# A change to a kernel

A Trainium2 kernel in raw Bass. Each change is traced through the code before it is run; then its result is given, and at the end why.

## The inputs

From the reference program:

~~~python
D_MODEL = 1024
BATCH = 1
SEQ = 2048
DEPTH = 1
DEC_BATCH = 8
DEC_SEQ = 16
PAST_LEN = 1024
CHUNK = 64
WINDOW = 128
WINDOW_CHUNKS = WINDOW // CHUNK
HEAD_DIM = 64
N_Q_HEADS = 8
N_KV_HEADS = 2
GROUP = N_Q_HEADS // N_KV_HEADS
ATTN_WIDTH = N_Q_HEADS * HEAD_DIM
KV_WIDTH = N_KV_HEADS * HEAD_DIM
CONV_CH = 512
CONV_K = 31
FFN_K = 3
D_FF = 2816
N_BUCKETS = 32
MAX_DISTANCE = 128
RMS_EPS = 1e-6
LN_EPS = 1e-5
NEG = -1e30
IN_SIZES = (ATTN_WIDTH, KV_WIDTH, KV_WIDTH, CONV_CH, CONV_CH, D_MODEL, D_MODEL)
IN_WIDTH = sum(IN_SIZES)
IN_SPLITS = tuple(int(s) for s in np.cumsum(IN_SIZES)[:-1])
kernel_name = "hybrid_swa_conformer_convffn_stream_step"
_drawn_inputs = setup_inputs
def setup_inputs(seed: int = 0) -> dict:
    key = jax.random.key(seed)
    ks = iter(jax.random.split(key, 40))
    f32 = jnp.float32
    def nrm(shape, scale):
        return jax.random.normal(next(ks), shape, f32) * scale
    def gain(shape):
        return 1.0 + nrm(shape, 0.05)
    L = DEPTH
    return {
        "x_prompt": nrm((BATCH, SEQ, D_MODEL), 1.0),
        "x_sample": nrm((DEC_BATCH, DEC_SEQ, D_MODEL), 1.0),
        "cache_k": nrm((L, DEC_BATCH, WINDOW, N_KV_HEADS, HEAD_DIM), 1.0),
        "cache_v": nrm((L, DEC_BATCH, WINDOW, N_KV_HEADS, HEAD_DIM), 1.0),
        "cache_conv": nrm((L, DEC_BATCH, CONV_K - 1, CONV_CH), 0.5),
        "cache_ffn": nrm((L, DEC_BATCH, FFN_K - 1, D_FF), 1.0),
        "c_prompt": nrm((BATCH, D_MODEL), 1.0),
        "c_sample": nrm((DEC_BATCH, D_MODEL), 1.0),
        "rel_table": nrm((N_BUCKETS, N_Q_HEADS), 0.5),
        "w_ada": nrm((L, D_MODEL, 6 * D_MODEL), 0.5 * D_MODEL ** -0.5),
        "b_ada": nrm((L, 6 * D_MODEL), 0.02),
        "g_pre_mix": gain((L, D_MODEL)),
        "g_post_mix": gain((L, D_MODEL)),
        "g_pre_ffn": gain((L, D_MODEL)),
        "g_post_ffn": gain((L, D_MODEL)),
        "w_in": nrm((L, D_MODEL, IN_WIDTH), D_MODEL ** -0.5),
        "sinks": nrm((L, N_Q_HEADS), 1.0),
        "w_o_attn": nrm((L, ATTN_WIDTH, D_MODEL), ATTN_WIDTH ** -0.5),
        "conv_w": nrm((L, CONV_K, CONV_CH), CONV_K ** -0.5),
        "conv_b": nrm((L, CONV_CH), 0.02),
        "ln_g": gain((L, CONV_CH)),
        "ln_b": nrm((L, CONV_CH), 0.02),
        "w_pw": nrm((L, CONV_CH, D_MODEL), CONV_CH ** -0.5),
        "w_out": nrm((L, D_MODEL, D_MODEL), D_MODEL ** -0.5),
        "w_gate": nrm((L, D_MODEL, D_FF), D_MODEL ** -0.5),
        "w_up": nrm((L, D_MODEL, D_FF), D_MODEL ** -0.5),
        "ffn_conv_w": nrm((L, FFN_K, D_FF), FFN_K ** -0.5),
        "ffn_conv_b": nrm((L, D_FF), 0.02),
        "w_down": nrm((L, D_FF, D_MODEL), D_FF ** -0.5),
    }
def setup_inputs(seed=0):
    import zlib
    import numpy as np
    out = dict(_drawn_inputs(seed))
    spreads = {}
    factors = {'g_post_mix': 3.793,
     'g_post_ffn': 4.095,
     'sinks': 8.0,
     'conv_b': 5.339,
     'ln_g': 3.453,
     'ln_b': 8.0,
     'ffn_conv_b': 8.0}
    for name, (base, spread) in spreads.items():
        noise = np.random.default_rng([zlib.crc32(name.encode()), seed]).standard_normal(out[name].shape)
        drawn = base * np.exp(spread * noise) if base else spread * noise
        out[name] = __import__('jax').numpy.asarray(drawn.astype(out[name].dtype))
    for name, factor in factors.items():
        out[name] = (out[name] * factor).astype(out[name].dtype)
    return out
~~~

## The kernel

This version passes the check below. Parts that the changes do not touch are left out, as marked.

~~~python
from contextlib import ExitStack, contextmanager
import numpy as np
import concourse.bass as bass
from concourse import mybir
ALU = mybir.AluOpType
ACT = mybir.ActivationFunctionType
AX = mybir.AxisListType
F32 = mybir.dt.float32
F16 = mybir.dt.float16
P = 128
D = 1024
KD = D // P
CHUNK = 64
HD = 64
CT = 4
TAPS = 31
FT = 22
FTAPS = 3
STREAMS = 8
SQ = 16
SKEYS = CHUNK + SQ
NVEC = 1 + STREAMS
# ... lines 23 to 25 left out
WSCALE = 64.0
UNSCALE = 1.0 / WSCALE
PROMPT = (704, 704, 640)
SAMPLE = (0, 0, STREAMS * SQ)
BLOCK = (352, 352, 384)
GROUPS = 3
T = 768
# ... lines 33 to 36 left out
U_IN, U_MIX, U_OUT, U_UP, U_DOWN, UNITS = 0, 30, 38, 46, 90, 106
KMAX = 11
T_IN, T_MIX, T_OUT, T_UP, T_DOWN, TILES = 0, 30, 46, 54, 98, 106
S_IN, S_MIX, S_OUT, S_UP, S_DOWN, STEPS = 0, 30, 46, 54, 98, 114
# ... lines 41 to 51 left out
SUM = events("pre", "mean", "var", "post", "ffn", "end")
# ... lines 53 to 55 left out
def steps_done(g, step, b=1):
    return 2 * (g * STEPS + step) + b + 1
def read_done(g, tile, parity, b):
    return g * TILES + tile + b + 1 - parity
def pieces(g, b):
    lo, hi = b * BLOCK[g], (b + 1) * BLOCK[g]
    if SAMPLE[g] and b == 1:
        return [(lo, PROMPT[g] - lo, False), (PROMPT[g], SAMPLE[g], True)]
    return [(lo, hi - lo, False)]
def streaming_layer(nc, x, w8, w11, w_ada, b_ada, cond, gains, rel, onehot, headmask, identity, sinks, sinks_s,
# ... lines 66 to 68 left out
    with ExitStack() as ctx:
# ... lines 70 to 73 left out
        def sem(name):
            return ctx.enter_context(nc.semaphore(name))
        main = bank("main", [P, 4, 512])
        ps_score = bank("ps_score", [P, 2, 512])
        ps_av = bank("ps_av", [P, 512])
        ps_pt = bank("ps_pt", [P, 512])
# ... lines 80 to 82 left out
        shared = sb("shared", [P, 18432])
        gates = shared[:, 0:16 * T].rearrange("p (m t) -> p m t", m=16)
        q = shared[:, 16 * T:20 * T].rearrange("p (m t) -> p m t", m=4)
        att = shared[:, 20 * T:24 * T].bitcast(F16).rearrange("p (s m t) -> p s m t", s=2, m=4)
# ... lines 87 to 90 left out
        dw = xres_words[:, 0:CT * T].rearrange("p (c t) -> p c t", c=CT)
# ... lines 92 to 101 left out
        yc = yc_words[:, :].bitcast(F16).rearrange("p (s c t) -> p s c t", s=2, c=CT)
# ... lines 103 to 106 left out
        kk = sb("kk", [P, CHUNK + T])
        vv = sb("vv", [P, CHUNK + T])
        glu = sb("glu", [P, CT, TAPS - 1 + 704])
        glu_s = sb("glu_s", [P, CT, STREAMS, TAPS - 1 + SQ])
        ks = sb("ks", [P, STREAMS, SKEYS])
        vw = sb("vw", [P, STREAMS, SKEYS])
# ... lines 113 to 115 left out
        newt, acc, acc_next = (small[:, n, :] for n in (0, 2, 4))
# ... lines 117 to 125 left out
        ident = sb("ident", [P, P])
        ones = sb("ones", [P, P])
        silu_c = sb("silu_c", [P, KD, NVEC])
# ... lines 129 to 143 left out
        cond_sb = shared[:, 0:KD * NVEC].rearrange("p (k n) -> p k n", k=KD)
        tanh_c = shared[:, 256:256 + KD * NVEC].rearrange("p (k n) -> p k n", k=KD)
# ... lines 146 to 151 stand in the diff
        first_in = sem("first_in")
        consts_in = sem("consts_in")
        x_in = [sem(f"x_in{b}") for b in range(2)]
        ada_in = [sem(f"ada_in{s}") for s in range(4)]
        w_in = [sem(f"w_in{s}") for s in range(2)]
        stored = sem("stored")
        w_hi = sem("w_hi")
        w_lo = sem("w_lo")
# ... lines 160 to 165 stand in the diff
        sq_ready = sem("sq_ready")
        out_sq = sem("out_sq")
# ... lines 168 to 171 left out
        ss_acc = sem("ss_acc")
        ss_mm = sem("ss_mm")
# ... lines 174 to 192 left out
        att_ready = sem("att_ready")
        centred = sem("centred")
# ... lines 195 to 198 left out
        yc_ready = sem("yc_ready")
# ... lines 200 to 206 left out
        dve_own = sem("dve_own")
        dve_conv = sem("dve_conv")
        act_own = sem("act_own")
        block = ctx.enter_context(nc.Block())
        class Own:
# ... lines 212 to 218 left out
            def link(self, ins):
                self.mark(ins)
                self.wait()
            @contextmanager
            def loop(self, lo, hi, steps):
                at = self.n
                with self.eng.Fori(lo, hi) as i:
                    self.extra = (i - lo) * steps
                    yield i
                assert self.n - at == steps, (self.n - at, steps)
                self.extra = 0
                self.n = at + steps * (hi - lo)
        firsts = [(cond_sb, cond), (rel_sb, rel), (oh_sb, onehot), (ident[:, :], identity)]
        consts = [(gain_sb[:, :, :], gains), (bada_sb[:, :], b_ada), (mask_sb[:, :], headmask), (sink_sb[:, :], sinks),
                  (sink_s_sb[:, :], sinks_s), (convw_sb[:, :, :], conv_w), (convb_sb[:, :], conv_b),
                  (lng_sb[:, :], ln_g), (lnb_sb[:, :], ln_b), (fw_sb[:, :, :], fconv_w), (fb_sb[:, :], fconv_b),
                  (ks[:, :, 0:CHUNK], k_hist), (vw[:, :, 0:CHUNK], v_hist),
                  (ffn_hist_sb[:, :, :, :], ffn_hist)] + [
                  (glu_s[:, c, :, 0:TAPS - 1], conv_hist[:, c, :, :]) for c in range(CT)]
        CONSTS = 16 * len(consts)
# ... lines 239 to 245 stand in the diff
            sp.dma_start(y[:, :, START[g] + c0:START[g] + c1], xres[:, :, c0:c1]).then_inc(stored, 16)
        def apply_steps(g, index):
# ... lines 248 to 252 left out
        def paired(g, step, unit, b):
            return steps_done(g, step - 1) + 2 * b + unit + 1
# ... lines 255 to 257 left out
        def _(sp):
            for dst, src in firsts:
                sp.dma_start(dst, src).then_inc(first_in, 16)
            def load_x(g, b, again=False):
                c = slice(b * BLOCK[g], (b + 1) * BLOCK[g])
                src = x[:, :, START[g] + c.start:START[g] + c.stop]
                dst = xres[:, :, c] if again else scratch[b][:, :, 0:BLOCK[g]]
                sp.dma_start(dst, src).then_inc(x_in[b], 16)
# ... lines 266 to 270 left out
            for dst, src in consts:
                sp.dma_start(dst, src).then_inc(consts_in, 16)
            for n in range(ADA_PAIRS):
                if n >= 4:
                    sp.wait_ge(ada_mm, n - 3)
                sp.dma_start(ada_raw[:, 2 * (n % 4):2 * (n % 4) + 2, :, :],
                             w_ada[2 * n:2 * n + 2, :, :, :].rearrange("u p k n -> p u k n"))\
                  .then_inc(ada_in[n % 4], 16)
# ... lines 279 to 286 stand in the diff
                        sp.wait_ge(ada_mm, ADA_PAIRS + 4 * (i - LATE_PAIR - 1) + s + 1)
                    sp.dma_start(ada_late[s], w_ada[bass.ds(2 * KD + 4 * (i - LATE_PAIR) + s, 1), :, :, :]
                                 .rearrange("u p k n -> p (u k) n")).then_inc(ada_in[s], 16)
            for g in range(GROUPS):
                if g > 0:
                    for s in range(2):
                        sp.wait_ge(w_lo, g * UNITS + s - 1)
                        unit8(s, s)
                    sp.wait_ge(mm, 2 * g * STEPS)
# ... lines 296 to 299 left out
                def units8(lo, hi, late=False):
                    with sp.Fori(lo, hi) as i:
# ... lines 302 to 309 stand in the diff
                        sp.wait_ge(att_ready, ITEM0[g + 1])
                        for b in range(2):
# ... lines 312 to 318 stand in the diff
                        units8(lo, hi)
                for lo, hi in ((0, 2), (2, KD)):
                    if lo > 0 and g < GROUPS - 1:
                        sp.wait_ge(gelu_ready, 2 * (g + 1) * FT)
                        load_x(g + 1, 0)
                    with sp.Fori(lo, hi) as i:
                        for s in range(2):
                            sp.wait_ge(w_lo, g * UNITS + U_DOWN + 2 * i + s - 1)
# ... lines 327 to 329 left out
            for b in range(2):
                sp.wait_ge(y_ready, 2 * (GROUPS - 1) + b + 1)
# ... lines 332 to 357 left out
        def _(pe):
            def split_product(out, s, kw, nk, moving, k0, cols, start, stop, parts=None):
# ... lines 360 to 369 left out
            def column_sums(g, kind, b):
                B = BLOCK[g]
                pe.wait_ge(ss_acc, ACC[kind, g, b])
                pe.matmul(ps_score[:, b, 0:B], ones[:, :], acc[:, b * B:(b + 1) * B], start=True, stop=True)\
                  .then_inc(ss_mm, 1)
            def token_sums(g, kind, b):
                B, Q = BLOCK[g], BLOCK[g] // 4
# ... lines 377 to 386 left out
            def spread(g, kind, b):
                Q = BLOCK[g] // 4
# ... lines 389 to 393 left out
            def psum_free(g, tile, b, parity):
                if isinstance(tile, int) and g * TILES + tile < 2:
                    return
                pe.wait_ge(free[parity], read_done(g, tile - 2, parity, b))
            def plain(g, unit, tile, parity, b):
                pe.wait_ge(w_lo, g * UNITS + unit + 1)
                psum_free(g, tile, b, parity)
                cols = slice(b * BLOCK[g], (b + 1) * BLOCK[g])
                split_product(main[:, 2 * parity + b, 0:BLOCK[g]], parity, 0, KD, hm, 0, cols,
                              True, True).then_inc(mm, 1)
# ... lines 404 to 415 left out
            def item_transpose(g, n):
                pe.wait_ge(probs, ITEM0[g] + n + 1)
                for r in range(4):
                    ins = pe.transpose(ps_pt[:, P * r:P * r + P], prob[:, P * r:P * r + P], ident[:, :])
                ins.then_inc(pt_ready, 1)
            def item_output(g, n):
                pe.wait_ge(pt_copied, ITEM0[g] + n + 1)
                for j in range(2):
                    ins = pe.matmul(ps_av[64 * j:64 * j + 64, P:P + 256], vtok[:, 64 * j:64 * j + 64],
                                    pt[:, 256 * j:256 * j + 256], start=True, stop=True)
                ins.then_inc(av_ready, 1)
            def sample_scores(g, n):
                item = ITEM0[g] + n
# ... lines 429 to 436 left out
            def sample_transpose(g, n):
                pe.wait_ge(probs, ITEM0[g] + n + 1)
                for s in range(4):
                    ins = pe.transpose(ps_pt[0:SKEYS, P * s:P * s + P], prob[:, SKEYS * s:SKEYS * s + SKEYS],
                                       ident[:, :])
                ins.then_inc(pt_ready, 1)
            def sample_output(g, n):
# ... lines 444 to 463 left out
                token_sums(0, "pre", b)
                spread(0, "pre", b)
# ... lines 466 to 498 stand in the diff
                for unit in range(2):
                    plain(g, unit, unit, unit, 0)
                if g > 0:
                    token_sums(g, "pre", 1)
                    spread(g, "pre", 1)
# ... lines 504 to 543 stand in the diff
                                  w_out_parts[:, slot]).then_inc(mm, 1)
                pe.wait_ge(mg_lo, g * 2 * KD + 2 * KD - 1)
                for n in range(2):
                    pe.wait_ge(w_lo, g * UNITS + U_OUT + n + 1)
                    out_pass(0, n, n, w_out_slot(n), 0)
                with pe.Fori(1, 4) as i:
                    for s in range(2):
                        pe.wait_ge(w_lo, g * UNITS + U_OUT + 2 * i + s + 1)
# ... lines 552 to 598 left out
        def _(act):
            own = Own(act, act_own)
            def high(g, unit, s, nk, steps, n=None):
                act.wait_ge(w_in[s], 8 * (g * UNITS + unit - s) + 16)
                if steps is not None:
                    act.wait_ge(mm, steps)
                dst = whl[:, s, 0, 0:nk, :] if n is None else w_out_parts[:, w_out_slot(n), 0]
                act.activation(dst, raw[:, s, 0:nk, :], ACT.Copy, scale=WSCALE)
                act.activation(raw[:, s, 0:nk, :], raw[:, s, 0:nk, :], ACT.Copy, scale=WSCALE).then_inc(w_hi, 1)
            def tile_read(g, step, b):
                act.wait_ge(mm, steps_done(g, step, b))
            def blk(g, b):
                return slice(b * BLOCK[g], (b + 1) * BLOCK[g])
# ... lines 612 to 617 left out
            def high_of_h(g, b, index, steps):
                for k in steps:
                    act.wait_ge(xa_ready, apply_base(g, index) + k + 1)
                    c0, w, _ = pieces(g, b)[-1 if k == KD else 0]
                    at = c0 - b * BLOCK[g]
# ... lines 623 to 632 left out
            def stage_prompt(g, n):
                item = ITEM0[g] + n
# ... lines 635 to 639 left out
            def exp_item(g, n, width):
                act.wait_ge(shifted, ITEM0[g] + n + 1)
                act.activation(esink[:, :], esink[:, :], ACT.Exp)
                act.activation(prob[:, 0:width], prob[:, 0:width], ACT.Exp).then_inc(exped, 1)
            def copy_prompt(g, n):
                act.wait_ge(pt_ready, ITEM0[g] + n + 1)
                act.activation(vtok[:, 0:P], ps_av[:, 0:P], ACT.Copy)
                act.activation(pt, ps_pt[:, :], ACT.Copy).then_inc(pt_copied, 1)
            def stage_sample(g, n):
# ... lines 649 to 651 left out
                for j in range(2):
                    for m in range(4):
                        ins = act.activation(
                            qz[64 * j:64 * j + 64, :, :].rearrange("p s (t h) -> p s t h", h=8)[:, :, :, 4 * j + m],
                            q[64 * j:64 * j + 64, m, c0:c0 + 4 * SQ].rearrange("p (s t) -> p s t", s=4), ACT.Copy)
                ins.then_inc(staged, 1)
            def copy_sample(g, n):
                act.wait_ge(pt_ready, ITEM0[g] + n + 1)
# ... lines 660 to 669 stand in the diff
                tile_read(g, step, b)
# ... lines 671 to 697 stand in the diff
            for g in range(GROUPS):
                B = BLOCK[g]
                if g == 0:
                    for b in range(2):
                        act.wait_ge(x_in[b], 16)
                        square(scratch[b][:, :, 0:B], squares_first[b][:, :, 0:B])
# ... lines 704 to 709 stand in the diff
                    square(scratch[1][:, :, 0:B], squares_later[:, :, 0:B])
                    act.wait_ge(y_ready, 2 * g)
                    all_high_of_h(g, 0, 0)
# ... lines 713 to 761 stand in the diff
                for b in range(2):
                    sqrt_of(g, "var", b)
                for b in range(2):
                    act.wait_ge(ln_ready, 2 * g + b + 1)
                    for c in range(CT):
                        ins = act.activation(dw[:, c, blk(g, b)], dw[:, c, blk(g, b)], ACT.Identity,
                                             scale=lng_sb[:, c:c + 1], bias=lnb_sb[:, c:c + 1])
                    own.link(ins)
                    act.activation(q[:, :, blk(g, b)], dw[:, :, blk(g, b)], ACT.Tanh).then_inc(silu_ready, 1)
                for b in range(2):
                    act.wait_ge(swish_ready, 2 * g + b + 1)
                    act.activation(yc[:, 0, :, blk(g, b)], dw[:, :, blk(g, b)], ACT.Copy).then_inc(yc_hi, 1)
                def mix(m, s, last=False):
                    high(g, U_MIX + m + 1, 1 - s, KD, steps_done(g, S_MIX + 2 * m - 1), 0 if last else None)
                    for b in range(2):
                        act.wait_ge(mg_ready, 2 * (g * KD + m) + b + 1)
                        act.activation(hm[:, 0, bass.ds(m, 1), blk(g, b)].rearrange("p o t -> p (o t)"),
                                       small[:, 2, blk(g, b)], ACT.Copy, scale=0.5 * UNSCALE).then_inc(mg_hi, 1)
# ... lines 780 to 913 left out
        def _(dve):
            own = Own(dve, dve_own)
            def blk(g, b):
                return slice(b * BLOCK[g], (b + 1) * BLOCK[g])
# ... lines 918 to 956 left out
            def feature_sum(dst, src):
                return dve.tensor_reduce(dst, src.rearrange("p k t -> p t k"), AX.X, ALU.add)
            def reciprocal_root(g, kind, b, scale, eps):
                Q = BLOCK[g] // 4
# ... lines 961 to 976 left out
            def over_tiles(a, n):
                return a.unsqueeze(1).broadcast_to([P, n, a.shape[1]])
# ... lines 979 to 1072 left out
            def sample_logits(g, n):
                dve.wait_ge(scores, ITEM0[g] + n + 1)
                own.link(dve.tensor_tensor(prob[:, 0:4 * SKEYS].rearrange("p (s w) -> p s w", s=4),
                                           ps_score[:, 0, 0:4 * SKEYS].rearrange("p (s w) -> p s w", s=4),
                                           over_tiles(bias_s[:, :], 4), ALU.add))
                shift_rows(SKEYS, sink_s_sb[:, 0:1].broadcast_to([P, 4]))
# ... lines 1079 to 1088 left out
            def normalise(g, n, keys):
                dve.wait_ge(exped, ITEM0[g] + n + 1)
                own.link(dve.tensor_reduce(rowsum[:, :], rows(keys), AX.X, ALU.add))
                own.link(dve.tensor_tensor(rowsum[:, :], rowsum[:, :], esink[:, :], ALU.add))
                own.link(dve.reciprocal(rowsum[:, :], rowsum[:, :]))
                dve.tensor_tensor(rows(keys), rows(keys), over_keys(rowsum[:, :], keys), ALU.mult).then_inc(probs, 1)
            def attention_out(g, n):
                dve.wait_ge(av_ready, ITEM0[g] + n + 1)
                src = ps_av[:, P:P + 256].rearrange("p (m t) -> p m t", m=4)
                cols = bass.ds(n * CHUNK, CHUNK)
                own.link(dve.tensor_copy(att[:, 0, :, cols], src))
                dve.tensor_tensor(att[:, 1, :, cols], src, att[:, 0, :, cols], ALU.subtract).then_inc(att_ready, 1)
            def sample_out(g, n):
# ... lines 1102 to 1104 left out
                hi, lo = (att[:, part, :, c0:c0 + 4 * SQ].rearrange("p m (s t) -> p m s t", s=4) for part in (0, 1))
                for m in range(4):
                    own.mark(dve.tensor_copy(hi[:, m], src[:, m]))
                own.wait()
# ... lines 1109 to 1121 stand in the diff
                    if sample:
                        out = glu_s[:, bass.ds(c, 1), :, TAPS - 1:TAPS - 1 + SQ].rearrange("p o s t -> p (o s) t")
                        value, gate = (a.rearrange("p (s t) -> p s t", t=SQ) for a in (value, gate))
# ... lines 1125 to 1127 left out
                ins.then_inc(free[1], 1)
# ... lines 1129 to 1132 left out
            def conv_taps(g, c, taps, count):
                parts = conv_parts(g)
                for j in taps:
                    for n, (c0, w, sample) in enumerate(parts):
# ... lines 1137 to 1145 left out
                        else:
                            dve.wait_ge(dve_conv, count + len(parts) * (j - 1) + n + 1)
                            ins = dve.scalar_tensor_tensor(out=out, in0=src, scalar=tap, in1=out,
                                                           op0=ALU.mult, op1=ALU.add)
                        ins.then_inc(dve_conv, 1)
            conv_done = [0]
            for g in range(GROUPS):
                B = BLOCK[g]
                if g == 0:
                    for b in range(2):
# ... lines 1156 to 1163 stand in the diff
                    for k in range(KD):
                        low_of_h(g, 0, 0, k)
                    reciprocal_root(g, "pre", 1, 1.0 / D, RMS_EPS)
# ... lines 1167 to 1169 left out
                if SAMPLE[g]:
                    dve.memset(qz, 0.0).then_inc(qz_cleared, 1)
# ... lines 1172 to 1222 stand in the diff
                    reciprocal_root(g, "var", b, 1.0 / (CT * P), LN_EPS)
                    dve.tensor_tensor(dw[:, :, blk(g, b)], dw[:, :, blk(g, b)], over_tiles(rstd(g, "var", b), CT),
                                      ALU.mult).then_inc(ln_ready, 1)
# ... lines 1226 to 1230 left out
                for b in range(2):
                    dve.wait_ge(yc_hi, 2 * g + b + 1)
                    dve.tensor_tensor(yc[:, 1, :, blk(g, b)], dw[:, :, blk(g, b)], yc[:, 0, :, blk(g, b)],
                                      ALU.subtract).then_inc(yc_ready, 1)
# ... lines 1235 to 1374 left out
def kernel(**inputs):
# ... lines 1376 to 1382 left out
    def tiles(w):
        return w.reshape(w.shape[0] // P, P, w.shape[1] // P, P).transpose(2, 1, 0, 3)
    w_in = a["w_in"][0]
    pairs = np.arange(512).reshape(2, 4, HD).transpose(1, 0, 2).reshape(-1)
    wq, wk, wv, wa, wb, wga, wgb = np.split(w_in, np.cumsum([512, 128, 128, 512, 512, 1024]), axis=1)
# ... lines 1388 to 1394 stand in the diff
    for j in range(4):
        rel4[j, :, j] = a["rel_table"]
    c_all = np.concatenate([a["c_prompt"], a["c_sample"]], axis=0)
# ... lines 1398 to 1401 left out
    ins = {
# ... lines 1403 to 1411 left out
        "headmask": np.tile(np.eye(8, dtype=np.float32), (SQ, 1)),
        "identity": np.eye(P, dtype=np.float32),
        "sinks": sink_rows,
        "sinks_s": np.tile(sinks, SQ)[:, None],
# ... lines 1416 to 1448 left out
        return np.concatenate([old, new.transpose(1, 2, 0)], axis=1).reshape(1, STREAMS, 128, 2, HD)
# ... lines 1450 to 1457 left out
~~~

## The check

Each version is built for the chip and then run in the instruction-level simulator with its race detector on. The run must end, and the outputs must be finite and agree with the reference within bounds. A version can fail by a data race, a semaphore race, a deadlock, NaN or inf, wrong values, a read of memory that it has not written, or a refusal by the build. The simulator fills memory that was never written with NaN and refuses most reads of bytes that still belong to an earlier tile. The race detector takes semaphore waits and drains, with what follows from them, as order. Queue order serves between TensorE's matmuls and transposes, except in the row-tile case below; on another engine it does not order a compute instruction's write after an earlier compute instruction's read, whatever the distance. It also counts as data races, when nothing orders them, two engines on one PSUM bank and 32-partition quadrant, reads included; two matmuls from different row tiles of one tiling mode into one bank and quadrant; and two Pool instructions in which different Q7 cores both read or both write the same 16 partitions, the cores being counted from each operand's start partition. A wait on an engine's compute instruction covers its earlier compute instructions. Most reads of SBUF or PSUM bytes last written under another tensor's name are refused, padding included.

## Change 1, to the kernel above

~~~diff
--- before.py
+++ after.py
@@ -146,6 +146,7 @@
         oh_sb = shared[:, 512:512 + 8 * 191].rearrange("p (x r) -> p x r", r=8)
         rel_sb = shared[:, 384:416]
         bias_prod = shared[:, 2304:2304 + SKEYS * 8].rearrange("p (w h) -> p w h", h=8)
+        ada_rows = shared[0:NVEC, 12288:12288 + 2 * D]
         ada_raw = shared[:, 4096:4096 + 8 * KD * P].rearrange("p (s k n) -> p s k n", s=8, k=KD)
         ada_late = [yc_words[:, n * KD * P:(n + 1) * KD * P].rearrange("p (k n) -> p k n", k=KD) for n in range(3)] + [
             small[:, 3:5, :].rearrange("p a t -> p (a t)")[:, 0:KD * P].rearrange("p (k n) -> p k n", k=KD)]
@@ -160,6 +161,8 @@
         mm = sem("mm")
         free = [sem(f"free{p}") for p in range(2)]
         ada_mm = sem("ada_mm")
+        ada_copied = sem("ada_copied")
+        ada_turned = sem("ada_turned")
         bias_mm = sem("bias_mm")
         cond_tanh = sem("cond_tanh")
         cond_ready = sem("cond_ready")
@@ -239,7 +242,7 @@
         FIRSTS = 16 * len(firsts)
         ADA_PAIRS = 2 * KD // 2
         ADA_LATE = 4 * KD
-        LATE_PAIR = 5
+        LATE_PAIR = 1
         OUTPUTS = 6 + 10
         def store_y(sp, g, b):
             c0, c1 = b * BLOCK[g], (b + 1) * BLOCK[g]
@@ -279,8 +282,8 @@
                 if n == 3:
                     for s in range(2):
                         unit8(s, s)
-            def late_units(i):
-                for s in range(4):
+            def late_units(i, slots):
+                for s in slots:
                     if isinstance(i, int):
                         sp.wait_ge(h_ready, 2)
                     else:
@@ -302,8 +305,8 @@
                         for s in range(2):
                             sp.wait_ge(w_lo, g * UNITS + 2 * i + s - 1)
                             unit8(2 * i + s, s)
-                        if late:
-                            late_units(i)
+                            if late:
+                                late_units(i, (2 * s, 2 * s + 1))
                 for lo, hi in ((1, U_OUT // 2), (U_OUT // 2, U_DOWN // 2)):
                     if lo > 1:
                         sp.wait_ge(yc_ready, 2 * g + 2)
@@ -312,7 +315,7 @@
                             load_x(g, b, again=True)
                     if g == 0 and lo == 1:
                         units8(lo, LATE_PAIR + 1)
-                        late_units(LATE_PAIR)
+                        late_units(LATE_PAIR, range(4))
                         units8(LATE_PAIR + 1, LATE_PAIR + ADA_LATE // 4, True)
                         units8(LATE_PAIR + ADA_LATE // 4, hi)
                     else:
@@ -466,33 +469,40 @@
             pe.wait_ge(cond_ready, 1)
             for n in range(ADA_PAIRS):
                 pe.wait_ge(ada_in[n % 4], 16 * (n // 4) + 16)
-                for u in range(2):
-                    for k in range(KD):
-                        ins = pe.matmul(ps_pt[:, NVEC * (2 * n + u):NVEC * (2 * n + u + 1)],
-                                        ada_raw[:, 2 * (n % 4) + u, k, :], silu_c[:, k, :],
-                                        start=(k == 0), stop=(k == KD - 1))
+                if n >= 2:
+                    pe.wait_ge(ada_copied, n - 1)
+                out = (ps_av, ps_pt)[n % 2][0:NVEC, 0:2 * P].rearrange("p (u n) -> p u n", u=2)
+                for k in range(KD):
+                    ins = pe.matmul(out, silu_c[:, k, :], ada_raw[:, 2 * (n % 4):2 * (n % 4) + 2, k, :],
+                                    start=(k == 0), stop=(k == KD - 1))
                 ins.then_inc(ada_mm, 1)
-            def late_products(i, half):
-                for s in range(4):
-                    pe.wait_ge(ada_in[s], 16 * (i - LATE_PAIR + 1 + ADA_PAIRS // 4))
-                    for k in range(KD):
-                        ins = pe.matmul(ps_score[:, half, bass.ds(256 + NVEC * (4 * (i - LATE_PAIR - 4 * half) + s),
-                                                                  NVEC)],
-                                        ada_late[s][:, k, :], silu_c[:, k, :], start=(k == 0), stop=(k == KD - 1))
-                    ins.then_inc(ada_mm, 1)
+            pe.wait_ge(ada_copied, ADA_PAIRS)
+            for u in range(2 * KD):
+                ins = pe.transpose(ps_pt[:, 256 + NVEC * u:256 + NVEC * u + NVEC], ada_rows[:, P * u:P * u + P],
+                                   ident[0:NVEC, 0:NVEC])
+            ins.then_inc(ada_turned, 1)
+            def late_product(i, half, s):
+                pe.wait_ge(ada_in[s], 16 * (i - LATE_PAIR + 1 + ADA_PAIRS // 4))
+                at = 256 + NVEC * (4 * (i - LATE_PAIR - 4 * half) + s)
+                for k in range(KD):
+                    ins = pe.matmul(ps_score[:, half, bass.ds(at, NVEC)],
+                                    ada_late[s][:, k, :], silu_c[:, k, :], start=(k == 0), stop=(k == KD - 1))
+                ins.then_inc(ada_mm, 1)
             PROMPT_ITEM = (item_scores, item_transpose, item_output)
-            SAMPLE_ITEM = (sample_scores, sample_transpose, sample_output)
-            def pair(g, n, item, kinds):
+            def pair(g, n, kinds=None, late=None):
+                def between(part, slots):
+                    if kinds:
+                        kinds[part](g, n - 4)
+                    if late is not None:
+                        for s in slots:
+                            late_product(n, late, s)
                 plain(g, 2 * n, 2 * n, 0, 0)
-                if kinds:
-                    kinds[0](g, item)
+                between(0, ())
                 plain(g, 2 * n, 2 * n, 0, 1)
                 plain(g, 2 * n + 1, 2 * n + 1, 1, 0)
-                if kinds:
-                    kinds[1](g, item)
+                between(1, (0, 1))
                 plain(g, 2 * n + 1, 2 * n + 1, 1, 1)
-                if kinds:
-                    kinds[2](g, item)
+                between(2, (2, 3))
             for g in range(GROUPS):
                 B = BLOCK[g]
                 pe.wait_ge(h_ready, 4 * g + 1)
@@ -504,40 +514,53 @@
                 pe.wait_ge(h_ready, 4 * g + 2)
                 for unit in range(2):
                     plain(g, unit, unit, unit, 1)
-                with pe.Fori(1, 3) as i:
-                    pair(g, i, None, None)
+                late = 0 if g == 0 else None
+                with pe.Fori(1, 4) as i:
+                    pair(g, i, late=late)
+                pair(g, 4, PROMPT_ITEM, late=late)
                 if g == 0:
-                    for i in range(3, LATE_PAIR):
-                        pair(g, i, i - 3, PROMPT_ITEM)
-                    for half in range(2):
-                        with pe.Fori(LATE_PAIR + 4 * half, LATE_PAIR + 4 * half + 4) as i:
-                            pair(g, i, i - 3, PROMPT_ITEM)
-                            late_products(i, half)
+                    with pe.Fori(5, 9) as i:
+                        pair(g, i, PROMPT_ITEM, late=1)
+                with pe.Fori(9 if g == 0 else 5, 14) as i:
+                    pair(g, i, PROMPT_ITEM)
+                plain(g, 28, 28, 0, 0)
+                if g < GROUPS - 1:
+                    item_scores(g, 10)
+                    plain(g, 28, 28, 0, 1)
+                    plain(g, 29, 29, 1, 0)
+                    item_transpose(g, 10)
+                    for b in range(2):
+                        column_sums(g, "mean", b)
+                    plain(g, 29, 29, 1, 1)
+                    item_output(g, 10)
                 else:
-                    with pe.Fori(3, 13) as i:
-                        pair(g, i, i - 3, PROMPT_ITEM)
-                if g < GROUPS - 1:
-                    pair(g, 13, 10, PROMPT_ITEM)
-                    pair(g, 14, None, None)
-                else:
-                    pair(g, 13, 10, SAMPLE_ITEM)
-                    pair(g, 14, 11, SAMPLE_ITEM)
-                for b in range(2):
-                    column_sums(g, "mean", b)
+                    sample_scores(g, 10)
+                    plain(g, 28, 28, 0, 1)
+                    sample_transpose(g, 10)
+                    plain(g, 29, 29, 1, 0)
+                    sample_output(g, 10)
+                    sample_scores(g, 11)
+                    plain(g, 29, 29, 1, 1)
+                    sample_transpose(g, 11)
+                    sample_output(g, 11)
+                    for b in range(2):
+                        column_sums(g, "mean", b)
                 for b in range(2):
                     token_sums(g, "var", b)
                     spread(g, "var", b)
+                def mix(m, s):
+                    pe.wait_ge(w_lo, g * UNITS + U_MIX + m + 1)
+                    for half, src in ((0, att), (1, yc)):
+                        if half == 1:
+                            pe.wait_ge(yc_ready, 2 * g + 2)
+                        for b in range(2):
+                            psum_free(g, T_MIX + 2 * m + half, b, half)
+                            split_product(main[:, 2 * half + b, 0:B], s, 4 * half, 4, src, 0,
+                                          slice(b * B, (b + 1) * B), True, True).then_inc(mm, 1)
                 pe.wait_ge(att_ready, ITEM0[g + 1])
-                pe.wait_ge(yc_ready, 2 * g + 2)
                 with pe.Fori(0, 4) as i:
                     for s in range(2):
-                        m = 2 * i + s
-                        pe.wait_ge(w_lo, g * UNITS + U_MIX + m + 1)
-                        for half, src in ((0, att), (1, yc)):
-                            for b in range(2):
-                                psum_free(g, T_MIX + 2 * m + half, b, half)
-                                split_product(main[:, 2 * half + b, 0:B], s, 4 * half, 4, src, 0,
-                                              slice(b * B, (b + 1) * B), True, True).then_inc(mm, 1)
+                        mix(2 * i + s, s)
                 def out_pass(b, n, s, slot, first):
                     pe.wait_ge(free[s], g * TILES + T_OUT + KD // 2 * b + first)
                     split_product(main[:, 2 * s + b, 0:B], s, 0, KD, hm, 0, slice(b * B, (b + 1) * B), True, True,
@@ -660,10 +683,12 @@
                 act.activation(vtok_s[0:SKEYS, :], ps_score[0:SKEYS, 1, :], ACT.Copy)
                 act.activation(pt[0:SKEYS, :], ps_pt[0:SKEYS, :], ACT.Copy).then_inc(pt_copied, 1)
             PROMPT_ITEM = (stage_prompt, lambda g, n: exp_item(g, n, 512), copy_prompt)
-            SAMPLE_ITEM = (stage_sample, lambda g, n: exp_item(g, n, 4 * SKEYS), copy_sample)
             def glu_tanh(g, step, b):
-                tile_read(g, step, b)
-                act.wait_ge(free[1], read_done(g, step - 1, 1, b))
+                if isinstance(step, int) and step == 0:
+                    act.wait_ge(mm, paired(g, S_IN, 0, b))
+                else:
+                    tile_read(g, step, b)
+                    act.wait_ge(free[1], read_done(g, step - 1, 1, b))
                 act.activation(small[:, 0, blk(g, b)], main[:, b, 0:BLOCK[g]], ACT.Tanh, scale=0.5 * UNSCALE)\
                    .then_inc(free[0], 1)
             def gate_tanh(g, step, parity, b):
@@ -671,27 +696,40 @@
                 act.activation(gates[:, bass.ds(step - 14, 1), blk(g, b)].rearrange("p o t -> p (o t)"),
                                main[:, 2 * parity + b, 0:BLOCK[g]], ACT.Tanh, scale=0.5 * UNSCALE)\
                    .then_inc(free[parity], 1)
-            def pair(g, n, item, kinds, what):
+            def q_tile(g, step, parity, b):
+                read_out(g, step, parity, b, q[:, step - 2, blk(g, b)], UNSCALE * HD ** -0.5).then_inc(free[parity], 1)
+            def kv_tile(g, step, parity, b):
+                dst, dst_s = ((kk, ks), (vv, vw))[parity]
+                if b == 0 and g > 0:
+                    own.link(act.activation(dst[:, 0:CHUNK], dst[:, PROMPT[g - 1]:PROMPT[g - 1] + CHUNK], ACT.Copy))
+                tile_read(g, step, b)
+                for c0, w, sample in pieces(g, b):
+                    at = c0 - b * BLOCK[g]
+                    src = main[:, 2 * parity + b, at:at + w]
+                    if sample:
+                        ins = act.activation(dst_s[:, :, CHUNK:SKEYS],
+                                             src.rearrange("p (s t) -> p s t", t=SQ), ACT.Copy, scale=UNSCALE)
+                    else:
+                        ins = act.activation(dst[:, CHUNK + c0:CHUNK + c0 + w], src, ACT.Copy, scale=UNSCALE)
+                ins.then_inc(free[parity], 1)
+            def pair(g, n, tile, kinds=None):
+                item = n - 4
                 if kinds:
                     kinds[0](g, item)
                 high(g, 2 * n + 1, 1, KD, steps_done(g, 2 * n - 1))
-                if what == "glu":
-                    glu_tanh(g, 2 * n, 0)
-                else:
-                    gate_tanh(g, 2 * n, 0, 0)
+                tile(g, 2 * n, 0, 0)
                 if kinds:
                     kinds[1](g, item)
-                if what == "glu":
-                    glu_tanh(g, 2 * n, 1)
-                else:
-                    gate_tanh(g, 2 * n, 0, 1)
+                tile(g, 2 * n, 0, 1)
                 high(g, 2 * n + 2, 0, KD, steps_done(g, 2 * n))
-                if what != "glu":
-                    gate_tanh(g, 2 * n + 1, 1, 0)
+                if tile is not glu_gate:
+                    tile(g, 2 * n + 1, 1, 0)
                 if kinds:
                     kinds[2](g, item)
-                if what != "glu":
-                    gate_tanh(g, 2 * n + 1, 1, 1)
+                if tile is not glu_gate:
+                    tile(g, 2 * n + 1, 1, 1)
+            def glu_gate(g, step, parity, b):
+                glu_tanh(g, step, b)
             def read_out(g, step, parity, b, dst, scale):
                 tile_read(g, step, b)
                 return act.activation(dst, main[:, 2 * parity + b, 0:BLOCK[g]], ACT.Copy, scale=scale)
@@ -704,6 +742,10 @@
                         sqrt_of(g, "pre", b)
                     high(0, 0, 0, KD, None)
                     high(0, 1, 1, KD, None)
+                    for n in range(ADA_PAIRS):
+                        act.wait_ge(ada_mm, n + 1)
+                        act.activation(ada_rows[:, 2 * P * n:2 * P * n + 2 * P],
+                                       (ps_av, ps_pt)[n % 2][0:NVEC, 0:2 * P], ACT.Copy).then_inc(ada_copied, 1)
                     all_high_of_h(g, 0, 0)
                 else:
                     act.wait_ge(x_in[1], 16 * (2 * g + 1))
@@ -713,49 +755,36 @@
                     sqrt_of(g, "pre", 1)
                 all_high_of_h(g, 1, 1)
                 for b in range(2):
-                    for m in range(2):
-                        act.wait_ge(mm, paired(g, S_IN, m, b))
-                        act.activation(q[:, m, blk(g, b)], main[:, 2 * m + b, 0:B], ACT.Copy,
-                                       scale=UNSCALE * HD ** -0.5).then_inc(free[m], 1)
-                        if b == 1:
-                            high(g, m + 2, m, KD, paired(g, S_IN, m, 1))
-                for m in range(2, 4):
-                    if m == 3:
-                        high(g, m + 1, 0, KD, steps_done(g, m - 1))
-                    for b in range(2):
-                        read_out(g, m, m - 2, b, q[:, m, blk(g, b)], UNSCALE * HD ** -0.5).then_inc(free[m - 2], 1)
-                for p, dst, dst_s in ((0, kk, ks), (1, vv, vw)):
-                    m = 4 + p
-                    high(g, m + 1, (m + 1) % 2, KD, steps_done(g, m - 1))
-                    if g > 0:
-                        own.link(act.activation(dst[:, 0:CHUNK], dst[:, PROMPT[g - 1]:PROMPT[g - 1] + CHUNK], ACT.Copy))
-                    for b in range(2):
-                        tile_read(g, m, b)
-                        for c0, w, sample in pieces(g, b):
-                            at = c0 - b * B
-                            src = main[:, 2 * p + b, at:at + w]
-                            if sample:
-                                ins = act.activation(dst_s[:, :, CHUNK:SKEYS],
-                                                     src.rearrange("p (s t) -> p s t", t=SQ), ACT.Copy, scale=UNSCALE)
-                            else:
-                                ins = act.activation(dst[:, CHUNK + c0:CHUNK + c0 + w], src, ACT.Copy, scale=UNSCALE)
-                        ins.then_inc(free[p], 1)
+                    glu_tanh(g, 0, b)
+                high(g, 2, 0, KD, paired(g, S_IN, 0, 1))
+                act.wait_ge(free[1], read_done(g, 1, 1, 1))
+                for n in range(1, 3):
+                    pair(g, n, q_tile)
+                pair(g, 3, kv_tile)
                 if g > 0:
                     act.wait_ge(stored, 16 * 2 * g)
                 for p in range(2):
-                    act.wait_ge(free[p], g * TILES + 6)
-                if g == 0:
-                    pair(g, 3, 0, PROMPT_ITEM, "glu")
-                with own.loop(4 if g == 0 else 3, 7, 0) as i:
-                    pair(g, i, i - 3, PROMPT_ITEM, "glu")
-                with own.loop(7, 13, 0) as i:
-                    pair(g, i, i - 3, PROMPT_ITEM, "gates")
+                    act.wait_ge(free[p], g * TILES + 8)
+                pair(g, 4, glu_gate, PROMPT_ITEM)
+                with own.loop(5, 7, 0) as i:
+                    pair(g, i, glu_gate, PROMPT_ITEM)
+                with own.loop(7, 14, 0) as i:
+                    pair(g, i, gate_tanh, PROMPT_ITEM)
                 if g < GROUPS - 1:
-                    pair(g, 13, 10, PROMPT_ITEM, "gates")
-                    pair(g, 14, None, None, "gates")
+                    pair(g, 14, gate_tanh, PROMPT_ITEM)
                 else:
-                    pair(g, 13, 10, SAMPLE_ITEM, "gates")
-                    pair(g, 14, 11, SAMPLE_ITEM, "gates")
+                    stage_sample(g, 10)
+                    high(g, 29, 1, KD, steps_done(g, 27))
+                    gate_tanh(g, 28, 0, 0)
+                    exp_item(g, 10, 4 * SKEYS)
+                    gate_tanh(g, 28, 0, 1)
+                    copy_sample(g, 10)
+                    high(g, 30, 0, KD, steps_done(g, 28))
+                    gate_tanh(g, 29, 1, 0)
+                    stage_sample(g, 11)
+                    exp_item(g, 11, 4 * SKEYS)
+                    gate_tanh(g, 29, 1, 1)
+                    copy_sample(g, 11)
                 for b in range(2):
                     act.wait_ge(centred, 2 * g + b + 1)
                     square(dw[:, :, blk(g, b)], q[:, :, blk(g, b)])
@@ -1109,13 +1138,14 @@
                 for m in range(4):
                     ins = dve.tensor_tensor(lo[:, m], src[:, m], hi[:, m], ALU.subtract)
                 ins.then_inc(att_ready, 1)
-            PROMPT_ITEM = (logits, lambda g, n: normalise(g, n, P), attention_out)
-            SAMPLE_ITEM = (sample_logits, lambda g, n: normalise(g, n, SKEYS), sample_out)
+            def glu_pass(c):
+                return 0 if isinstance(c, int) and c == 0 else 6 + 2 * c
             def glu_tile(g, c, b):
+                step = glu_pass(c)
                 th = small[:, 0, blk(g, b)]
-                dve.wait_ge(free[0], read_done(g, 6 + 2 * c, 0, b))
+                dve.wait_ge(free[0], read_done(g, step, 0, b))
                 own.link(dve.tensor_scalar(th, th, 0.5 * UNSCALE, 0.5 * UNSCALE, ALU.mult, ALU.add))
-                dve.wait_ge(mm, steps_done(g, 7 + 2 * c, b))
+                dve.wait_ge(mm, steps_done(g, step + 1, b))
                 for c0, w, sample in pieces(g, b):
                     at = c0 - b * BLOCK[g]
                     value, gate = main[:, 2 + b, at:at + w], small[:, 0, c0:c0 + w]
@@ -1156,8 +1186,8 @@
                         square_sum(g, "pre", b, squares_first[b][:, :, 0:B])
                         reciprocal_root(g, "pre", b, 1.0 / D, RMS_EPS)
                     bias_tables()
-                    dve.wait_ge(ada_mm, ADA_PAIRS)
-                    coefficients(ps_pt[:, 0:2 * KD * NVEC], 0)
+                    dve.wait_ge(ada_turned, 1)
+                    coefficients(ps_pt[:, 256:256 + 2 * KD * NVEC], 0)
                     modulated(g, 0, 0, scratch[0], rstd(g, "pre", 0))
                 else:
                     square_sum(g, "pre", 1, squares_later[:, :, 0:B])
@@ -1172,51 +1202,65 @@
                 if g > 0:
                     own.link(dve.tensor_copy(glu[:, :, 0:TAPS - 1],
                                              glu[:, :, PROMPT[g - 1]:PROMPT[g - 1] + TAPS - 1]))
-                def glu_pair(c, first_chunk=False):
-                    logits(g, c, first_chunk)
-                    normalise(g, c, P)
-                    for b in range(2):
-                        glu_tile(g, c, b)
-                    attention_out(g, c)
-                if g == 0:
-                    glu_pair(0, True)
-                with own.loop(1 if g == 0 else 0, CT, 10) as c:
-                    glu_pair(c)
-                dve.wait_ge(free[1], read_done(g, 13, 1, 1))
+                for b in range(2):
+                    glu_tile(g, 0, b)
                 per_tile = TAPS * len(conv_parts(g))
-                def gate_pair(c, half, item, kinds):
-                    count = conv_done[0] + c * per_tile
-                    taps = (range(0, 16), range(16, TAPS))[half]
-                    if kinds:
-                        kinds[0](g, item)
-                    conv_taps(g, c, taps[:8], count)
-                    if kinds:
-                        kinds[1](g, item)
-                    conv_taps(g, c, taps[8:], count)
-                    if kinds:
-                        kinds[2](g, item)
-                with own.loop(0, 3, 16) as c:
-                    gate_pair(c, 0, 2 * c + 4, PROMPT_ITEM)
-                    gate_pair(c, 1, 2 * c + 5, PROMPT_ITEM)
-                if g < GROUPS - 1:
-                    gate_pair(3, 0, 10, PROMPT_ITEM)
-                    gate_pair(3, 1, None, None)
-                else:
-                    gate_pair(3, 0, 10, SAMPLE_ITEM)
-                    gate_pair(3, 1, 11, SAMPLE_ITEM)
+                def taps(c, lo, hi):
+                    conv_taps(g, c, range(lo, hi), conv_done[0] + c * per_tile)
+                def glu_whole(c):
+                    dve.wait_ge(free[1], read_done(g, glu_pass(c) + 1, 1, 1))
+                glu_whole(0)
+                taps(0, 0, TAPS)
+                def item_pair(item, c, lo, hi, glu_c=None):
+                    logits(g, item, g == 0 and isinstance(item, int) and item == 0)
+                    mid = (lo + hi) // 2
+                    taps(c, lo, mid)
+                    normalise(g, item, P)
+                    if glu_c is not None:
+                        glu_tile(g, glu_c, 0)
+                    taps(c, mid, hi)
+                    attention_out(g, item)
+                    if glu_c is not None:
+                        glu_tile(g, glu_c, 1)
+                THIRDS = (0, 11, 21, TAPS)
+                item_pair(0, 0, 0, 0, 1)
+                glu_whole(1)
+                item_pair(1, 1, THIRDS[0], THIRDS[1], 2)
+                item_pair(2, 1, THIRDS[1], THIRDS[2], 3)
+                item_pair(3, 1, THIRDS[2], THIRDS[3])
+                glu_whole(3)
+                with own.loop(2, CT, 24) as c:
+                    for third in range(3):
+                        item_pair(3 * c - 2 + third, c, THIRDS[third], THIRDS[third + 1])
                 conv_done[0] += CT * per_tile
-                dve.wait_ge(dve_conv, conv_done[0])
                 if g == 0:
                     dve.wait_ge(ada_mm, ADA_PAIRS + ADA_LATE)
                     for half in range(2):
                         coefficients(ps_score[:, half, 256:256 + 2 * KD * NVEC], 2 + 2 * half)
-                for b in range(2):
-                    feature_sum(acc[:, blk(g, b)], dw[:, :, blk(g, b)]).then_inc(ss_acc, 1)
-                for b in range(2):
-                    dve.wait_ge(ss_mm, SUM["mean", g, b])
-                    own.link(dve.tensor_scalar(newt[:, blk(g, b)], ps_score[:, b, 0:B], 1.0 / (CT * P), None, ALU.mult))
-                    dve.tensor_tensor(dw[:, :, blk(g, b)], dw[:, :, blk(g, b)], over_tiles(newt[:, blk(g, b)], CT),
-                                      ALU.subtract).then_inc(centred, 1)
+                def channel_sums():
+                    dve.wait_ge(dve_conv, conv_done[0])
+                    for b in range(2):
+                        feature_sum(acc[:, blk(g, b)], dw[:, :, blk(g, b)]).then_inc(ss_acc, 1)
+                def centre():
+                    for b in range(2):
+                        dve.wait_ge(ss_mm, SUM["mean", g, b])
+                        own.link(dve.tensor_scalar(newt[:, blk(g, b)], ps_score[:, b, 0:B], 1.0 / (CT * P), None,
+                                                   ALU.mult))
+                        dve.tensor_tensor(dw[:, :, blk(g, b)], dw[:, :, blk(g, b)],
+                                          over_tiles(newt[:, blk(g, b)], CT), ALU.subtract).then_inc(centred, 1)
+                if g < GROUPS - 1:
+                    logits(g, 10)
+                    channel_sums()
+                    normalise(g, 10, P)
+                    centre()
+                    attention_out(g, 10)
+                else:
+                    for item in (10, 11):
+                        sample_logits(g, item)
+                        normalise(g, item, SKEYS)
+                        sample_out(g, item)
+                    channel_sums()
+                    centre()
                 for b in range(2):
                     square_sum(g, "var", b, q[:, :, blk(g, b)])
                 for b in range(2):
@@ -1388,7 +1432,7 @@
     glu_units = np.stack([tiles(wb), tiles(wa)], axis=1).reshape(8, P, KD, P)
     mix_units = np.concatenate([tiles(a["w_o_attn"][0][pairs]), tiles(a["w_pw"][0])], axis=2)
     up_units = np.stack([tiles(a["w_gate"][0]), tiles(a["w_up"][0])], axis=1).reshape(2 * FT, P, KD, P)
-    w8 = np.concatenate([tiles(wq[:, pairs]), tiles(wk), tiles(wv), glu_units, tiles(wga), tiles(wgb),
+    w8 = np.concatenate([glu_units[:2], tiles(wq[:, pairs]), tiles(wk), tiles(wv), glu_units[2:], tiles(wga), tiles(wgb),
                          mix_units, tiles(a["w_out"][0]), up_units], axis=0)
     w11 = tiles(a["w_down"][0]).reshape(KD, P, 2, KMAX, P).transpose(0, 2, 1, 3, 4).reshape(2 * KD, P, KMAX, P)
     rel4 = np.zeros((4, 32, 4, 8), np.float32)
~~~

### Trace

1. Diff inventory.
- Lines 146 and 160: `ada_rows` is placed in `shared` (partitions 0 to 8, words 12288 to 14335), with new semaphores `ada_copied` and `ada_turned`.
- Line 242: `LATE_PAIR` goes from 5 to 1.
- SP: `late_units` takes slots and is interleaved with the unit loads.
- PE setup: ada products become [9, 2, 128] rows alternating `ps_av` and `ps_pt`. ACT copies them out, and 16 transposes put them in `ps_pt` columns 256 to 399.
- PE: `late_product` is spread inside pairs 1 to 8. Items start at pair 4 (item n-4). Item 10 sits around tiles 28 and 29, with "mean" sums inside it. The `yc_ready` wait moves into `mix`.
- ACT: glu tile 0 comes first, then q (tiles 2 to 5), k and v (6, 7), glu 8 to 13, gates 14 to 29.
- DVE: `glu_pass`, items interleaved with conv taps, late `coefficients` placed after item 9 and before item 10, channel sums inside item 10.
- Host: weight units are reordered.

2. Does the weight order match? `glu_units[:2]` are units 0 and 1 (wb0, wa0). Four q units take 2 to 5, k is 6, v is 7, and the other six glu units take 8 to 13. `glu_pass` gives 0, 8, 10, 12, and `q[:, step - 2, ...]` gives m = 0 to 3. The numbers agree.

3. Ada setup. ADA_PAIRS = 8. Each product streams 256 fp32 columns, 1 KiB, inside one bank. PE n=2 reuses `ps_av` after `ada_copied` 1, the copy of n=0; n=7 waits for 6, the copy of n=5. The transposes wait for 8, so every row is written and ACT has left `ps_pt`. Each transpose has 9 input partitions and a 9x9 identity, which is legal. DVE reads columns 256 to 399 after `ada_turned` 1.

4. Does `ada_rows` clobber anything? `ada_raw` ends at 4096 + 8192 = 12288, exactly where the rows begin. They overlap `q` (12288 to 15359), whose first new write is `q_tile` for tile 2. That follows a wait on `mm` from a PE product issued after the transposes, and a wait on an engine's compute instruction covers its earlier compute instructions. This overlap is closed.

5. Can setup deadlock? ACT's copies follow `high(0, 1, 1, KD, None)`, which needs `unit8(1, 1)`. SP issues that at n == 3, before its first `ada_mm` wait at n = 4. It then waits for `ada_mm` 1, which needs no copy. There is no cycle. The PSUM bank of the bias product is in a left-out part, so its relation to the new `ps_av` writes cannot be judged.

6. Late loads. SP issues i = 1, then i = 2 to 8, eight rounds of four, 32 units. At i = 2, slot s waits for `ada_mm` 8 + s + 1, the product of round 1. PE round i waits for `ada_in[s]` at 16(i - 1 + 1 + 2) = 48 first and 160 last. Two earlier pair loads plus eight rounds give 160. Columns are 256 + 9(4(i - 1 - 4 half) + s), so i = 1 to 4 and i = 5 to 8 each cover 256 to 399 of one bank.

7. Do late products collide with logits? In pair 4, slots 0 and 1 follow `item_transpose`, which waits for `probs` of the item. DVE increments that after its logits. Slots 2 and 3 follow as well. The next item's scores come from the same PE queue. These rounds are ordered.

8. Free counts. Tile 0: ACT raises `free[0]` to b + 1 and DVE waits for `read_done(g, 0, 0, b)` = b + 1. Tile 1: DVE raises `free[1]` to 1 and 2, and ACT waits for `read_done(g, 1, 1, 1)` = 2. Tiles 2, 4 and 6 bring `free[0]` to 8 and 3, 5 and 7 do the same for `free[1]`, matching `g * TILES + 8`. PE tile 2 waits for tile 0. The totals agree.

9. The DVE conv loop: c = 2 has items 2, 3, 4 by `3 * c - 2 + third`, yet items 0 to 3 were already done. Checked again: 3*2 - 2 = 4, so c = 2 gives 4, 5, 6 and c = 3 gives 7, 8, 9. In groups 0 and 1 item 10 follows, eleven in all. The own count per trip is 24: three items at 8 each, against the old 16 for two.

10. The moved coefficients, g = 0. DVE order is now: `attention_out` of item 9; `dve.wait_ge(ada_mm, ADA_PAIRS + ADA_LATE)`; `coefficients(ps_score[:, half, 256:...])` for both banks; then `logits(g, 10)`. Formerly they followed item 10 completely, and PE's next `ps_score` write was `column_sums`, held by `ss_acc`, which DVE raised after the coefficients. What now holds PE off `ps_score`?

11. PE order is: pair 13 (item 9), `plain(g, 28, 28, 0, 0)`, then `item_scores(g, 10)`. `plain` needs `w_lo` and `free[0]` for tile 26. ACT raises the latter in its gate pass, after the item 9 exponentials at most. The printed DVE item code around the coefficients raises neither.

12. Could `item_scores` or `stage_prompt` hide a closing wait? Their bodies are left out. They are called with `ITEM0[g] + n` style counts, and between item 9 and `logits(10)` the printed item counters (`probs`, `att_ready`) get no increment after the coefficient reads. The newest value available is `att_ready` from `attention_out(9)`, which precedes those reads. A wait for any later `probs` or `att_ready` count, from item 10, would need these very scores first. So item waits leave the coefficient reads unordered with the scores of item 10.

13. Are the scores in `ps_score`? `sample_logits` reads `ps_score[:, 0, ...]`. Late products leave columns 0 to 255 of both banks free while prompt items run, as two halves of 256 score columns require. `ps_av` holds vtok in 0:128 and outputs in 128:384, and `ps_pt` takes the transposes. The scores use the same banks and quadrants as the coefficient reads. Disjoint columns do not help: the Trainium skill's PSUM page makes TensorE write against VectorE read a collision per bank and quadrant.

14. Other places. "mean" sums in `ps_score` wait for `ss_acc`, raised after `logits(g, 10)`. `mix` waits for `yc_ready` before its first `yc` half. For the last group `sample_out` of item 11 precedes `channel_sums`, so PE's sums come after. No second fault appears.

15. Weighing: setup and counts hold. The coefficient reads of `ps_score` banks 0 and 1 against PE's scores for item 10 in group 0 have lost their order, and a detector that works from waits should report this even where timing separates them. The remaining doubt is the unseen score code. The forecast is a data race on a PSUM bank.

Verdict before the run: it fails with a data race (chance of passing: 14 in 100).

### Result

The version failed with a data race.

~~~text
PsumBankConflict: PSUM bank conflict (core 0): PE WRITE(ps_score) and the earlier DVE READ(ps_score) both use PSUM bank 4, partitions 0-31, and nothing orders them: the earlier instruction is DVE instruction #452 and engine PE is only synchronized with DVE instructions through #451.
Prior Instruction I-12160 : DVE TensorTensor wait:S[ada_mm]>=40 out=[dt.float32@mod_set+144:[[432, 128], [1, 144]]] in=[dt.float32@ps_score_set+256:[[1024, 128], [1, 144]], dt.float32@bada_sb_set+16:[[48, 128], [1, 16], [0, 9]]] op=AluOpType.add  update:S[dve_own]++1
Current Instruction I-1802 :  PE Matmult wait:S[att_ready]>=10 out=[dt.float32@ps_score_set:[[1024, 128], [1, 128]]] in=[dt.float32@xres_words_set+5632:[[6144, 64], [1, 128]], dt.float32@xres_words_set+4096:[[6144, 64], [1, 128]]] start_tensor_calc=True stop_tensor_calc=True tile_size=(64, 128) tile_position=(0, 0) 
~~~

## Trying a fix

Steps 10 to 12 found it: the wait `att_ready` >= 10 reaches DVE #451, while #452 reads `ps_score_set+256`. The reads need a later signal, `ss_acc`, so they go behind `logits(g, 10)`. Likely the same slip: `taps(0, 0, TAPS)` overtakes ACT's `stored` wait on `xres`.

~~~diff
--- before.py
+++ after.py
@@ -1211,4 +1211,6 @@
                     dve.wait_ge(free[1], read_done(g, glu_pass(c) + 1, 1, 1))
                 glu_whole(0)
+                if g > 0:
+                    dve.wait_ge(stored, 16 * 2 * g)
                 taps(0, 0, TAPS)
                 def item_pair(item, c, lo, hi, glu_c=None):
@@ -1234,8 +1236,4 @@
                         item_pair(3 * c - 2 + third, c, THIRDS[third], THIRDS[third + 1])
                 conv_done[0] += CT * per_tile
-                if g == 0:
-                    dve.wait_ge(ada_mm, ADA_PAIRS + ADA_LATE)
-                    for half in range(2):
-                        coefficients(ps_score[:, half, 256:256 + 2 * KD * NVEC], 2 + 2 * half)
                 def channel_sums():
                     dve.wait_ge(dve_conv, conv_done[0])
@@ -1251,4 +1249,8 @@
                 if g < GROUPS - 1:
                     logits(g, 10)
+                    if g == 0:
+                        dve.wait_ge(ada_mm, ADA_PAIRS + ADA_LATE)
+                        for half in range(2):
+                            coefficients(ps_score[:, half, 256:256 + 2 * KD * NVEC], 2 + 2 * half)
                     channel_sums()
                     normalise(g, 10, P)
~~~

`logits(g, 10)` waits for the scores, and PE next writes `ps_score` in `column_sums`, behind `ss_acc`, which follows the coefficients. Columns from 256 keep their data, as under earlier items. The `stored` count equals ACT's own; glu tile 0 is already read, so PE and ACT can reach pair 4 without DVE's taps, and no cycle shows. The remaining risk is a hidden alias in groups 1 and 2, which the failing run may not have reached. Chance of passing: 69 in 100.

The patched version passed the check.

The run confirms that the moved `coefficients` block is now ordered; the patched version was not run on a chip. The move is a cure by real order, and its reads no longer run ahead of item 10's scores. The `stored` wait before `taps(0, 0, TAPS)` guessed at left-out lines: no message named such a race and no run tested the hunk alone. The printed lines put `dw` in `xres_words` and drop the order that DVE had through the scores of item 0, which followed ACT's `stored` wait. Whether a left-out wait orders those taps after the stores is not printed, so the hunk may close a real race or be surplus order.

## Why change 1 failed

The rule is one bank and quadrant, not one address. It stands in the message, the check and the Trainium skill's PSUM page.

Before the change the reads stood after all of item 10, and PE's next printed `ps_score` write was `column_sums`, held by `ss_acc`, which DVE raised after them.

On a chip (not run) both sides may start right after item 9. The PSUM page says such an overlap raises `PSUM_COLLISION` and mostly gives the reader wrong data, so harm is possible.

The trace in hindsight. The forecast before the first run was right, and by the real cause. Steps 10 to 12 decided it. Recounted and standing: 16(i + 2) gives 48 to 160, columns 256 to 399, 32 late products.

Steps 12 and 13 rested on the left-out body of `item_scores`, and the message settles both the wait and the tensor written. Step 5's open point, the unseen bias product against the new `ps_av` writes, is cleared for the simulator by the patched version, which keeps that setup. Step 14 named no second fault, and no run showed one, but it did not look at `taps(0, 0, TAPS)` against the stores of `xres`; the passing run has the added wait, so it does not clear the change as first written on that point.

To carry over. When reads of a shared PSUM bank are moved earlier on one engine, find the other engine's next access to that bank and quadrant, read or write, whatever its columns, and check that it waits for a signal raised by the last moved read or by something ordered after it, and not by the instruction just before them.
